# A change to a kernel

A Trainium2 kernel in Tile. Each change is traced through the code before it is run; then its result is given, and at the end why.

## The inputs

From the reference program:

~~~python
D_MODEL = 1024
BATCH = 1
SEQ = 512
DEPTH = 1
HEAD_DIM = 64
MIX_WIDTH = D_MODEL
N_HEADS_A = (MIX_WIDTH // 2) // HEAD_DIM
N_HEADS_B = (MIX_WIDTH // 2) // HEAD_DIM
D_NOPE = HEAD_DIM
D_ROPE = HEAD_DIM // 2
KV_RANK = 2 * HEAD_DIM
V_DIM = HEAD_DIM
IDX_HEADS = 8
IDX_DIM = HEAD_DIM
TOPK_MAX = 256
Q_BLOCK = 128
DILATED_PATTERNS = ((128, 1), (512, 4), (2048, 16))
CROSS_HEADS = 4
CROSS_HEAD_DIM = D_MODEL // CROSS_HEADS
MEM_TOKENS = 256
D_FF = 4 * D_MODEL
ROPE_THETA = 10000.0
NORM_EPS = 1e-6
IN_SIZES = (N_HEADS_A * D_NOPE,
            N_HEADS_A * D_ROPE,
            KV_RANK,
            D_ROPE,
            IDX_HEADS * IDX_DIM,
            IDX_DIM,
            IDX_HEADS,
            3 * N_HEADS_B * HEAD_DIM)
IN_COLS = 512 + 256 + 128 + 32 + 512 + 64 + 8 + 1536 if D_MODEL == 1024 else int(np.sum(IN_SIZES))
DEPTH_2 = 2
GRID_W = 64
CTX_LEN = 256
MIX_WIDTH_2 = D_MODEL
S5_WIDTH = (3 * MIX_WIDTH_2) // 4
S5_H = 16
S5_P = 64
CONV_K = 3
def setup_inputs(seed=0):
    out = dict(first_inputs(seed))
    for name, value in second_inputs(seed + 1).items():
        if name != "x":
            out[name + "_2"] = value
    return out
def setup_inputs(seed=0):
    import zlib
    import numpy as np
    out = dict(_drawn_inputs(seed))
    spreads = {}
    factors = {'norm_mix_g': 3.369,
     'kv_norm_g': 8.0,
     'norm_cross_g': 8.0,
     'norm_mem_g': 8.0,
     'norm_mlp_g': 3.66,
     'norm_final_g': 3.396,
     'ctx_2': 64.0,
     'c_ctx_2': 64.0,
     'norm_g_2': 8.0,
     'ada_b_2': 3.788,
     's5_lam_re_2': 64.0,
     's5_lam_im_2': 38.976,
     's5_log_step_2': 55.712,
     's5_b_re_2': 48.64,
     's5_b_im_2': 45.264,
     's5_c_re_2': 51.76,
     's5_c_im_2': 54.728,
     's5_d_2': 7.582,
     's5_glu_w_2': 2.945,
     's5_glu_b_2': 42.579,
     'pool_scale_2': 40.98,
     'final_g_2': 7.983}
    for name, (base, spread) in spreads.items():
        noise = np.random.default_rng([zlib.crc32(name.encode()), seed]).standard_normal(out[name].shape)
        drawn = base * np.exp(spread * noise) if base else spread * noise
        out[name] = __import__('jax').numpy.asarray(drawn.astype(out[name].dtype))
    for name, factor in factors.items():
        out[name] = (out[name] * factor).astype(out[name].dtype)
    return out
~~~

## The kernel

This version passes the check below. Parts that the changes do not touch are left out, as marked.

~~~python
import math
from itertools import chain
import numpy as np
import concourse.bass as bass
import concourse.tile as tile
from concourse import bacc, mybir
from concourse._compat import with_exitstack
from concourse.bass_utils import run_bass_kernel_spmd
from concourse.masks import make_identity
F32 = mybir.dt.float32
F32R = mybir.dt.float32r
AF = mybir.ActivationFunctionType
OP = mybir.AluOpType
AX = mybir.AxisListType
PSUM = bass.MemoryType.PSUM
S = 512
# ... lines 17 to 20 left out
def shape_constants():
# ... lines 22 to 56 left out
    for g, win in enumerate((2, 4, 8, 16)):
        m = np.zeros((S, S))
        for q in range(S):
            lo, hi = max(q - win // 2, 0), min(q + win // 2, S)
# ... lines 61 to 68 left out
class Net:
# ... lines 70 to 75 left out
    def setup(self):
# ... lines 77 to 83 left out
        self.ps = P("ps", 1, space=PSUM)
# ... lines 85 to 93 left out
    def b8(self, name, shape, dtype=F32, pool=None):
        return (pool or self.big).tile(list(shape), dtype, tag="b8", name=self.nm(name))
    def wload(self, src, nk, cols, tile=None, parts=1):
# ... lines 97 to 104 left out
        for j in range(parts):
            u = slice(j * nk // parts, (j + 1) * nk // parts)
# ... lines 107 to 112 left out
            for k in range(u.start, u.stop, m):
                k = slice(k, min(k + m, u.stop))
# ... lines 115 to 117 left out
    def bank(self, tag, bufs):
        return self.ps.tile([128, 512], F32, tag=tag, bufs=bufs, name=self.nm(tag))
    def mm(self):
        return self.bank("mm", 3)
    def trp(self):
        return self.bank("tr", 2)
# ... lines 124 to 137 left out
    def mm3(self, out, ks, first=True, final=True):
        nc = self.nc
        n = len(ks)
        for i, ((lh, ll), (rh, rl)) in enumerate(ks):
# ... lines 142 to 159 left out
    def tok(self, hT, w, i, c, evac):
        wh, wl = w
        n = wh.shape[2]
        p = self.mm()[:, :n]
        t = slice(i * 128, i * 128 + 128)
        self.mm3(p, [((h[:, t], l[:, t]), (wh[:, k], wl[:, k])) for k, (h, l) in enumerate(hT)])
        self.flush()
        evac(i, c, n, p)
    def gemm_ch(self, hT, W, cols, evac, first=0, ready=()):
# ... lines 169 to 172 left out
        for g, parts in groups:
            ws = [ready[n] if n < len(ready) else self.wload(W, nk, cols[n]) for n in g]
            self.step()
            for q in range(parts):
                t = slice(q * nt // parts, (q + 1) * nt // parts)
                for n, (wh, wl) in zip(g, ws):
                    for m in range(wh.shape[2] // 128):
                        p = self.mm()[:, :nt // parts]
                        u = slice(m * 128, m * 128 + 128)
                        self.mm3(p, [((wh[:, k, u], wl[:, k, u]), (h[:, t], l[:, t])) for k, (h, l) in enumerate(hT)])
                        self.flush()
                        evac(cols[n][0] + m * 128, t, p)
    def gemm_wide(self, hT, W, cols, evac, blocks=range(NB), then=None, ready=(), hold=False):
# ... lines 186 to 190 left out
        def part(p, i, q, w):
            t = slice(i * 128, i * 128 + 128)
# ... lines 193 to 195 left out
        for c in cols:
            n = c[1] - c[0]
            if then and c is cols[-1]:
                ws = [load(c, q) for q in range(2)]
                self.step()
                for i in blocks:
                    p = self.mm()[:, :n]
# ... lines 203 to 207 left out
            ps = {}
            for q in range(2):
                w = load(c, q)
                self.step()
                for i in blocks:
                    if q == 0:
                        ps[i] = (self.bank("pv", 1) if i == 3 else self.mm())[:, :n]
                    part(ps[i], i, q, w)
                    if q == 1:
                        evac(i, c[0], n, ps[i])
        if then and not hold:
            self.flush(True)
    def row(self, ap, dst, queue=None):
        (queue or self.nc.gpsimd).dma_start(dst, bass.AP(tensor=ap.tensor, offset=ap.offset, ap=[[0, 128], [1, dst.shape[1]]]))
        return dst
# ... lines 223 to 230 left out
    def new_T(self, what, nk=8, nt=S, pool=None):
        per = 2048 // nt
        g = [(self.b8(what + "h", (128, per, nt), F32R, pool), self.b8(what + "l", (128, per, nt), F32R, pool))
             for _ in range(nk // per)]
        return g, [(h[:, k], l[:, k]) for h, l in g for k in range(per)]
    def to_T(self, h, parts, i, perm=False):
        nc = self.nc
        t = slice(i * 128, i * 128 + 128)
        per = parts[0][0].shape[1]
        nk = per * len(parts)
        for k0 in range(0, nk, 4):
            p = self.trp().rearrange("p (k t) -> p k t", t=128)
            for k in range(4):
                nc.tensor.transpose(p[:, k], h[:, (k0 + k) * 128:(k0 + k + 1) * 128], self.ident)
            hi, lo = parts[k0 // per]
            k = k0 % per
# ... lines 247 to 266 left out
    def rope(self, src, dst, cos, sin, nh, d):
# ... lines 268 to 276 left out
        nc.vector.tensor_add(dst, a, b)
# ... lines 278 to 281 left out
    def tr(self, srcs, dst, vec=False):
# ... lines 283 to 285 left out
        for k, s in enumerate(srcs):
            nc.tensor.transpose(p[:m, k], s, self.ident)
        if vec:
            nc.vector.tensor_copy(dst, p[:m])
        else:
            nc.scalar.activation(dst, p[:m], AF.Copy)
    def proj(self):
# ... lines 293 to 295 left out
        ts = [slice(i * 128, i * 128 + 128) for i in range(NB)]
# ... lines 297 to 314 left out
        self.kaT = [self.b8("kaT", (128, 4, 512)) for _ in range(2)]
        self.qaT = [self.b8("qaT", (128, 4, 512)) for _ in range(2)]
        self.kbT = self.b8("kbT", (128, 4, 512), pool=self.big2)
        self.qbT = self.b8("qbT", (128, 4, 512), pool=self.big2)
        self.va = self.b8("va", (128, NB, 512), pool=self.big2)
        self.vb = self.b8("vb", (128, NB, 512), pool=self.big2)
        qk = [self.b8("qk", (128, 16, 128), F32R) for _ in range(2)]
# ... lines 322 to 352 left out
        def e_idx(i, c, n, p):
# ... lines 354 to 359 left out
            def late():
# ... lines 361 to 363 left out
                for b in range(2):
                    u, v = slice(64 * b, 64 * b + 64), slice(64 - 64 * b, 128 - 64 * b)
# ... lines 366 to 381 left out
        def e_b(dst, base):
            def f(i, c, n, p):
# ... lines 384 to 387 left out
                self.after(1, lambda: self.tr([t[:, :128], t[:, 128:]], dst[:, h0 // 2:h0 // 2 + 2, ts[i]], vec=bool(i % 2)))
# ... lines 389 to 402 left out
        for a in range(4):
            p = self.mm()
# ... lines 405 to 408 left out
        for i in range(NB):
            p = self.mm()
            nc.tensor.matmul(p, ckvT[:, ts[i]], wuv.rearrange("p h v -> p (h v)"), start=True, stop=True)
            nc.scalar.activation(self.va[:, i], p, AF.Copy)
        def e_qr(i, c, n, p):
            t = self.t4k("qr")[:, :256]
            self.rope(R3(sbuf(p, n), 32), R3(t, 32), c32[i], s32[i], 8, 32)
            def late():
# ... lines 417 to 419 left out
                for k in range(2):
                    for q in range(4):
                        dst, src = self.qaT[k][64:96, q, ts[i]], pp[q * 32:q * 32 + 32, k]
                        if q % 2:
                            nc.vector.tensor_copy(dst, src)
                        else:
                            nc.scalar.activation(dst, src, AF.Copy)
# ... lines 427 to 436 left out
    def index(self, i, qi, acc):
# ... lines 438 to 440 left out
        for h in range(8):
            p = self.bank("sc", 2)[:, :w]
# ... lines 443 to 469 left out
    def attend(self, i, kind):
        nc = self.nc
        w = (i + 1) * 128
        ts = slice(i * 128, i * 128 + 128)
        o = []
        def weights(hp):
            es = []
            for b in range(2):
                h = 2 * hp + b
                p = self.bank("sc", 2)[:, :w]
                u = slice(64 * b, 64 * b + 64)
# ... lines 481 to 488 left out
        def turn(es):
            pt = self.t4k("pt")
            for b, e in enumerate(es):
# ... lines 492 to 494 left out
                dst = pt[:, b * 512:b * 512 + w]
                if b:
                    nc.vector.tensor_copy(dst, pp[:, :w])
                else:
                    nc.scalar.activation(dst, pp[:, :w], AF.Copy)
            return pt
        def values(hp, pt):
            if hp == 0:
                o.append(self.bank("pv", 1).rearrange("p (h t) -> p h t", t=128))
# ... lines 504 to 530 left out
    def mem_path(self):
        nc, A = self.nc, self.A
        self.kcT = [self.b8("kcT", (128, 8, 256), F32R, self.big2) for _ in range(2)]
        self.vc = self.b8("vc", (128, 2, 1024), pool=self.big2)
# ... lines 535 to 539 left out
    def cross(self):
# ... lines 541 to 552 left out
        op.append((self.b8("och", (128, 4, 512), F32R, self.big2), self.b8("ocl", (128, 4, 512), F32R)))
# ... lines 554 to 557 left out
        def weights(i, h):
            ts = slice(i * 128, i * 128 + 128)
            p = self.bank("sc", 2)[:, :256]
# ... lines 561 to 569 left out
        def values(i, h, pt):
            ts = slice(i * 128, i * 128 + 128)
            if h % 2 == 0:
                o[0] = self.bank("pv", 1).rearrange("p (k t) -> p k t", t=128)
# ... lines 574 to 594 left out
        self.up0 = self.wload(A["w_up"][0], 8, (0, 256), tile=self.b8)
# ... lines 596 to 635 left out
    def ada(self):
# ... lines 637 to 647 left out
        for g in range(6):
# ... lines 649 to 671 left out
            def late(g=g, part=part, vs=vs, acc=acc, bt=bt, gt=gt):
                n = 64 * len(vs)
                p = self.bank("sc", 2)
                for v in vs:
                    for q in range(2):
                        u = slice(64 * v + 32 * q, 64 * v + 32 * q + 32)
                        nc.tensor.matmul(p[u], ones, acc[v][:, q * 512:q * 512 + 512], start=True, stop=True,
                                         tile_position=(0, u.start))
# ... lines 680 to 688 left out
    def chunk_major(self, p, UC, m0, n):
        nc = self.nc
        for m in range(128 // n):
            dst = UC[:n, :, m0 + m]
            src = p[m * n:(m + 1) * n].rearrange("p (g h) -> p g h", h=16)
            if m % 2:
                nc.vector.tensor_copy(dst, src)
            else:
                nc.scalar.activation(dst, src, AF.Copy)
# ... lines 698 to 705 left out
    def s5_inputs(self, hT, w, u, ctx):
        nc = self.nc
        n, nb = (32, 2) if ctx else (64, NB)
        UC = self.b8("UC", (128, 16, 8, 16))
# ... lines 710 to 725 left out
        V = nc.vector
# ... lines 727 to 736 left out
        V.tensor_scalar(n, n, 127.0, 8388608.0, op0=OP.add, op1=OP.mult)
        i = r.bitcast(mybir.dt.int32)
        V.tensor_copy(i, n)
        two = i.bitcast(F32)
# ... lines 741 to 743 left out
    def s5_load(self):
# ... lines 745 to 748 left out
        for r, ap in enumerate((A["s5_b_re_2"], A["s5_b_im_2"])):
# ... lines 750 to 755 left out
        for r, ap in enumerate((A["s5_c_re_2"], A["s5_c_im_2"])):
            yield
            for q0 in (0, 3):
                t = self.ptile("c")
# ... lines 760 to 765 left out
                    nc.tensor.transpose(p[:, q * 128:(q + 1) * 128], t[:, q * 128:(q + 1) * 128], self.ident)
                nc.scalar.activation(cp[:, r, q0 * 128:q0 * 128 + 384], p, AF.Copy, scale=(-1.0 if r else 1.0))
        self.ds = ds = self.pp.tile([128, 12], F32, tag="ds", bufs=1, name="ds")
        nc.vector.memset(ds, 0.0)
        dap = A["s5_d_2"]
        for q in range(4):
            for o in range(3):
                nc.sync.dma_start(ds[32 * q:32 * q + 16, o * 4:(o + 1) * 4],
                                  bass.AP(tensor=dap.tensor, offset=dap.offset + o * 256 + (q % 2) * 128 + (q // 2) * 16,
                                          ap=[[1, 16], [32, 4]]))
    def s5_tables(self):
        nc, A = self.nc, self.A
        V = nc.vector
        N = 48
        lre, lim, st, x1, x2, x3, x4, nr, ni, sn, s2, e1, kr, ki, den, dr = [
            t[:N, k * 128:(k + 1) * 128] for t in [self.ptile("tab") for _ in range(4)] for k in range(4)]
        for ap, dst in ((A["s5_lam_re_2"], lre), (A["s5_lam_im_2"], lim)):
            for q in range(6):
                nc.sync.dma_start(dst[q * 8:(q + 1) * 8].rearrange("l (g p) -> l g p", g=2),
                                    bass.AP(tensor=ap.tensor, offset=ap.offset + 1024 * q, ap=[[64, 8], [512, 2], [1, 64]]))
        ap = A["s5_log_step_2"]
        for q in range(6):
            nc.sync.dma_start(st[q * 8:(q + 1) * 8, 0:2],
                                bass.AP(tensor=ap.tensor, offset=ap.offset + 16 * q, ap=[[1, 8], [8, 2]]))
        V.tensor_copy(st[:, 2:4], self.exp(st[:, 0:2], [t[:, 0:2] for t in (x1, x2, x3, x4)], False))
        sb = st[:, 2:4][:, :, None].to_broadcast([N, 2, 64])
        R = lambda t: t.rearrange("p (g q) -> p g q", g=2)
        th = s2
        V.tensor_mul(R(th), R(lim), sb)
        V.tensor_mul(R(kr), R(lre), sb)
        yield
        V.tensor_copy(e1, self.exp(kr, (x1, x2, x3, x4), True))
        V.tensor_scalar(x1, th, 1.0 / (2 * math.pi), 12582912.0, op0=OP.mult, op1=OP.add)
        V.tensor_scalar(x1, x1, -12582912.0, None, op0=OP.add)
        c1, c2 = 6.28125, 0.0019340515136718750
        c3 = 2 * math.pi - c1 - c2
        for c in (c1, c2, c3):
            V.scalar_tensor_tensor(th, x1, -c, th, op0=OP.mult, op1=OP.add)
        V.tensor_scalar(th, th, -3.1415925, 3.1415925, op0=OP.max, op1=OP.min)
        nc.scalar.activation(sn, th, AF.Sin)
        nc.scalar.activation(x2, th, AF.Sin, scale=0.5)
        V.tensor_mul(x2, x2, x2)
        V.tensor_scalar(x2, x2, -2.0, None, op0=OP.mult)
        yield
        V.scalar_tensor_tensor(x3, x2, 1.0, e1, op0=OP.add, op1=OP.mult)
        V.tensor_add(nr, x3, x2)
        V.scalar_tensor_tensor(ni, e1, 1.0, sn, op0=OP.add, op1=OP.mult)
        V.tensor_mul(den, lre, lre)
        V.tensor_mul(dr, lim, lim)
        V.tensor_add(den, den, dr)
        V.reciprocal(dr, den)
        V.tensor_mul(kr, nr, lre)
        V.tensor_mul(x3, ni, lim)
        V.tensor_add(kr, kr, x3)
        V.tensor_mul(kr, kr, dr)
        V.tensor_mul(ki, ni, lre)
        V.tensor_mul(x3, nr, lim)
        V.tensor_sub(ki, ki, x3)
        V.tensor_mul(ki, ki, dr)
        V.tensor_scalar(nr, nr, 1.0, None, op0=OP.add)
        p = self.trp()
        for k, t in enumerate((nr, ni, kr, ki)):
            nc.tensor.transpose(p[:, k * 48:(k + 1) * 48], t, self.ident[:N, :N])
        yield
        pw = self.pp.tile([128, 864], F32, tag="pw", bufs=1, name="pw")[:, :864].rearrange("p (r e n) -> p r e n", r=2, e=9)
        kap = self.pp.tile([128, 2, 48], F32, tag="kap", bufs=1, name="kap")
        V.memset(pw[:, 0, 0], 1.0)
        V.memset(pw[:, 1, 0], 0.0)
        V.tensor_copy(pw[:, :, 1], p[:, :96].rearrange("p (r n) -> p r n", r=2))
        V.tensor_copy(kap, p[:, 96:192].rearrange("p (r n) -> p r n", r=2))
        t = self.ptile("pow")
        for n, e in ((1, 1), (2, 2), (4, 4)):
            src, by = pw[:, :, 1:1 + n], pw[:, :, e:e + 1].to_broadcast([128, 2, n, 48])
            w = n * 48
            u, v = [t[:, q * 192:q * 192 + w].rearrange("p (n g) -> p n g", n=n) for q in range(2)]
            V.tensor_mul(u, src[:, 0], by[:, 0])
            V.tensor_mul(v, src[:, 1], by[:, 1])
            V.tensor_sub(pw[:, 0, e + 1:e + 1 + n], u, v)
            V.tensor_mul(u, src[:, 0], by[:, 1])
            V.tensor_mul(v, src[:, 1], by[:, 0])
# ... lines 846 to 858 stand in the diff
            V.tensor_mul(a, re, re)
            V.tensor_mul(x, im, im)
            V.tensor_sub(a, a, x)
            V.scalar_tensor_tensor(c, re, 2.0, im, op0=OP.mult, op1=OP.mult)
            V.tensor_scalar(b, c, -1.0, None, op0=OP.mult)
            re, im = a, c
        return pw, kap
    def s5_matrices(self, pw, kap):
        nc, A = self.nc, self.A
        V = nc.vector
        self.WinD = self.dram.tile([128, 24, 2, 2, 128], F32, name="WinD")
        self.ED = self.dram.tile([128, 24, 2, 2, 128], F32, name="ED")
        self.WD = self.dram.tile([48, 16, 240], F32, name="WD")
        pp = self.ptile
        bb, cp = self.bb, self.cp
        v3 = lambda t: t[:, :384].rearrange("p (n h) -> p n h", h=16)
        for q0 in (0, 3):
            b0, b1 = [v3(bb[:, r, q0 * 128:]) for r in range(2)]
            t0, t1 = v3(pp("tmp")), v3(pp("tmp"))
            kb = [kap[:, r, q0 * 8:q0 * 8 + 24, None].to_broadcast([128, 24, 16]) for r in range(2)]
            V.tensor_mul(t0, b1, kb[1])
            V.tensor_mul(t1, b0, kb[1])
            V.tensor_mul(b0, b0, kb[0])
            V.tensor_mul(b1, b1, kb[0])
            V.tensor_sub(b0, b0, t0)
            V.tensor_add(b1, b1, t1)
        yield
        z0 = self.pp.tile([128, 12, 16], F32, tag="z0", bufs=1, name="z0")
        ds = self.ds
        for q in range(4):
            u = slice(32 * q, 32 * q + 32)
            V.tensor_mul(z0[u], self.ident[u, None, 32 * q:32 * q + 16].to_broadcast([32, 12, 16]),
                         ds[u, :, None].to_broadcast([32, 12, 16]))
        def cmul(e0, step, b, q, l0, n, minus):
            add, sub = (V.tensor_sub, V.tensor_add) if minus else (V.tensor_add, V.tensor_sub)
            lam, B, dst = [], [], []
            c0 = q * 8 + l0
            for r in range(2):
                a = pw[:, r, :, c0:c0 + 4].rearrange("p e l -> p l e")
                a = a[:, :, e0:e0 + n] if step > 0 else a[:, :, e0 - n + 1:e0 + 1][:, :, ::-1]
                lam.append(a[:, :, :, None].to_broadcast([128, 4, n, 16]))
                a = b[:, r, c0 * 16:c0 * 16 + 64].rearrange("p (l h) -> p l h", h=16)
                B.append(a[:, :, None, :].to_broadcast([128, 4, n, 16]))
            for im in range(2):
                o, t = [pp("cm")[:, :4 * n * 16].rearrange("p (l k h) -> p l k h", k=n, h=16) for _ in range(2)]
                V.tensor_mul(o, lam[0], B[im])
                V.tensor_mul(t, lam[1], B[1 - im])
                (sub if im else add)(o, o, t)
                dst.append(o)
            return dst
        for d in (1, 0):
            for o in range(3):
                q = 3 * d + o
                for l0 in (0, 4):
                    gl = slice(o * 8 + l0, o * 8 + l0 + 4)
                    w4 = cmul(0 if d else 7, 1 if d else -1, bb, q, l0, 8, True)
                    e4 = cmul(8 if d else 0, -1 if d else 1, cp, q, l0, 9, False)
                    yield
                    for r, w in enumerate(w4):
                        st = pp("wst")[:, :512]
                        p = self.trp()
                        for l in range(4):
                            nc.tensor.transpose(p[:, l * 128:(l + 1) * 128], w[:, l].rearrange("p k h -> p (k h)"), self.ident)
                        nc.scalar.activation(st, p, AF.Copy)
# ... lines 923 to 929 stand in the diff
                            for s in range(4):
                                g = s % 2
                                l = 2 * m + s // 2
                                u = slice(64 * g, 64 * g + 64)
                                n0 = (q * 8 + l0 + l) * 16
                                nc.tensor.matmul(p[32 * s:32 * s + 32, m], bb[u, r, n0:n0 + 32],
                                                 e4[r][u, l, 1 - k0:9 - k0].rearrange("p k h -> p (k h)"),
                                                 start=(r == 0), stop=(r == 1), tile_position=(64 * g, 32 * s))
                    st = pp("lag")[:, :256].rearrange("p (l n) -> p l n", l=2)
                    nc.scalar.activation(st, p, AF.Copy)
                    zl = slice(o * 4 + l0 // 2, o * 4 + l0 // 2 + 2)
                    if d:
                        V.tensor_add(z0[:, zl], p[:, :, 112:], z0[:, zl])
                    else:
                        V.tensor_add(st[:, :, 0:16], p[:, :, 0:16], z0[:, zl])
                    n0, n1 = (0, 112) if d else (112, 240)
                    for s in range(4):
                        g0 = o * 16 + (s % 2) * 8 + l0 + s // 2
                        nc.sync.dma_start(self.WD[g0:g0 + 3:2, :, n0:n1].rearrange("l h n -> h l n"),
                                          st[32 * s:32 * s + 16, :, :n1 - n0])
    def vectors(self):
        nc, A = self.nc, self.A
        t = self.t4k("vecs")[:32, :128]
        nc.gpsimd.dma_start(t[0:12], A["conv_w_2"][0].rearrange("k (a p) -> (k a) p", p=128))
        nc.gpsimd.dma_start(t[12:16], A["pool_scale_2"].rearrange("o (a p) -> (o a) p", p=128))
        nc.gpsimd.dma_start(t[16:22], A["s5_glu_b_2"].rearrange("o (a p) -> (o a) p", p=128))
        p = self.trp()
        nc.tensor.transpose(p[:, :22], t[:22], self.ident[:22, :22])
        v = self.const.tile([128, 22], F32, name="vecs")
        nc.vector.tensor_copy(v, p[:, :22])
        self.conv_w, self.pool_s, self.glu_b = v[:, 0:12], v[:, 12:16], v[:, 16:22]
    def prep(self):
        with self.tc.tile_pool(name="pp", bufs=7) as self.pp:
            yield from self.s5_load()
            tables = yield from self.s5_tables()
            yield
            yield
            yield from self.s5_matrices(*tables)
    def ptile(self, name):
        return self.pp.tile([128, 576], F32, tag="pp", name=self.nm(name))
    def nat(self, src, hi, lo):
        f = lambda a: a.rearrange("p (c k) -> p k c", k=8)
        return src.rearrange("p (k c) -> p k c", k=8), f(hi), f(lo)
    def gated(self, gate):
        nc = self.nc
        def f(i, c, n, p):
            t = self.t4k("gt")[:, :n]
            nc.vector.tensor_mul(t, p, gate[:, c:c + n])
            nc.vector.tensor_add(self.x[i][:, c:c + n], t, self.x[i][:, c:c + n])
        return f
    def even_in(self, aT, ws):
        nc, A = self.nc, self.A
        V = nc.vector
        W = A["even_w_in_2"][0]
        gf, G, shift = self.rows
        hp, hT = self.new_T("hl")
        def latent(i):
            x = self.x[i]
            r = self.rms(x, D, self.t4k("junk"))
            pos = self.t4k("pos")
            nc.sync.dma_start(pos, A["k_pos"][i * 128:(i + 1) * 128])
            V.scalar_tensor_tensor(x, x, r, gf, op0=OP.mult, op1=OP.mult)
            V.tensor_add(x, x, pos)
            self.norm_T(x, G, hp, i, shift, perm=True, wait=5)
        self.gemm_tok(aT, A["w_down"][0][7 * 512:], cols(0, D, 512), self.add_to_x, last=2, then=latent, hold=True)
        U = [self.b8("U", (128, 16, 128)) for _ in range(3)]
        ws = ws + [self.wload(W, 8, (512, 768))]
        for ctx, h in ((True, self.cT), (False, hT)):
            for w, u in zip(ws, U):
                self.s5_inputs(h, w, u, ctx)
            self.flush(True)
        return hT, U
    def even(self, hT, U, vpool):
        nc, A = self.nc, self.A
        V = nc.vector
        W = A["even_w_in_2"][0]
        St = vpool.tile([128, 96, 2, 2, 24], F32, name="St")
        fl = St.rearrange("p s d r g -> p (s d r g)")
        def steps(d, j0, dj, n, g0, gn, swap):
            a = ((95 - j0) * 96 + 48 if d else j0 * 96) + g0
            ap = [list(fl.ap[0]), [-96 * dj if d else 96 * dj, n], [-24 if swap else 24, 2], [1, gn]]
            return bass.AP(tensor=fl.tensor, offset=fl.offset + a + (24 if swap else 0), ap=ap)
        def tree(g0, gn):
            mt = [self.t4k("tree"), self.t4k("tree")]
            for lev in range(5):
                h = 1 << lev
                n = 16 // h
                for d in range(2):
                    m1, m2 = mt[d][:, :4 * n * gn].rearrange("p (k m r g) -> k p m r g", k=2, m=n, r=2)
                    to = lambda t: t.to_broadcast([128, n, 2, gn])
                    if lev:
                        P3 = self.s5P[:, lev - 1, :, d * 24 + g0:d * 24 + g0 + gn]
                        a, b = to(P3[:, None, 0:1]), to(P3[:, None, 1:3])
                    else:
                        a, b = [to(t[:, None, d, :, g0:g0 + gn]) for t in (self.s5A, self.s5B)]
                    dst = steps(d, 2 * h - 1, 2 * h, n, g0, gn, False)
                    V.tensor_mul(m1, a, steps(d, h - 1, 2 * h, n, g0, gn, False))
                    V.tensor_mul(m2, b, steps(d, h - 1, 2 * h, n, g0, gn, True))
                    V.tensor_add(m1, m1, dst)
                    V.tensor_add(dst, m1, m2)
        for gp in range(24):
            o, l = divmod(gp, 8)
            if gp % 2 == 0:
                win = self.t4k("win").rearrange("p (j d r n) -> p j d r n", j=2, d=2, r=2)
                nc.sync.dma_start(win, self.WinD[:, gp:gp + 2])
            p = self.bank("sc", 2)[:, :384].rearrange("p (r n) -> p r n", r=4)
# ... lines 1036 to 1042 stand in the diff
                V.tensor_copy(dst, p)
            else:
                nc.scalar.activation(dst, p, AF.Copy)
        tree(0, 16)
        tree(16, 8)
        def at(d, j, swap=False):
            a = (95 - j) * 96 + 48 if d else j * 96
            ap = [list(fl.ap[0]), [-24, 2] if swap else [24, 2], [1, 24]]
            return bass.AP(tensor=fl.tensor, offset=fl.offset + a + (24 if swap else 0), ap=ap)
        mt = self.const.tile([128, 192], F32, name="scan").rearrange("p (d m r g) -> d m p r g", d=2, m=2, r=2)
        with self.behind(3000):
            for j in range(32, 96):
                for d in range(2):
                    V.tensor_mul(mt[d][0], self.s5A[:, d], at(d, j - 1))
                for d in range(2):
                    V.tensor_mul(mt[d][1], self.s5B[:, d], at(d, j - 1, swap=True))
                for d in range(2):
                    V.tensor_add(mt[d][0], mt[d][0], at(d, j))
                for d in range(2):
                    V.tensor_add(at(d, j), mt[d][0], mt[d][1])
        sz = [self.b8("sz", (128, 4, 512)) for _ in range(2)]
        def e_z(c, ts, p):
            k = (c - D) // 128
            nc.scalar.activation(sz[k // 4][:, k % 4], p, AF.Silu)
        ub = [self.t4.tile([128, NB, 256], F32R, tag="t4", name=self.nm("ub")) for _ in range(2)]
        def e_ub(i, c, n, p):
            t = self.t4k("ubf")[:, :n]
            nc.scalar.activation(t, p, AF.Copy)
            self.split(t, ub[0][:, i], ub[1][:, i])
        self.gemm_tok(hT, W, [(768, 1024)], e_ub)
        zc = cols(D, 2 * D, 256)
        self.gemm_ch(hT, W, zc[3:] + zc[:3], e_z)
        Ts = []
        for o in range(3):
            T = self.b8("T", (128, 16, 128))
            for k in range(8):
                src = bass.AP(tensor=self.WD.tensor, offset=self.WD.offset + o * 16 * 3840 + (7 - k) * 16,
                              ap=[[240, 16], [3840, 16], [1, 128]])
                nc.sync.dma_start(T[k * 16:(k + 1) * 16], src)
            Ts.append(T)
        yf = [self.t4.tile([128, 2, 512], F32R, tag="t4", name=self.nm("yf")) for _ in range(2)]
        fw = self.t4k("fw")
        fb, cc = fw[:, 0:256].rearrange("p (m n) -> p m n", m=2), fw[:, 256:512]
        nc.gpsimd.memset(fb, 0.0)
        nc.gpsimd.dma_start(cc, A["k_chan"])
        for g in range(4):
            q = slice(64 * (g % 2), 64 * (g % 2) + 64)
            nc.gpsimd.dma_start(fb[q, g // 2, q], A["fnet_w_2"][0, g])
        p = self.trp()
        for tr in range(2):
            for m in range(2):
                k = 2 * tr + m
                nc.tensor.matmul(p[:, k * 128:(k + 1) * 128], cc[:, tr * 128:(tr + 1) * 128], fb[:, m], start=True, stop=True)
        w12 = fw[:, 512:1024]
        nc.scalar.activation(w12, p, AF.Copy)
        minus = fw[:, 256:512]
        nc.scalar.activation(minus, p[:, 256:], AF.Copy, scale=-1.0)
        pq = []
        for a, b in ((0, 258), (258, 514)):
            wh, wl = self.wload(A["k_dft"], 4, (a, b))
            t = self.t4k("pq")[:, :2 * (b - a)].rearrange("p (m n) -> p m n", m=2)
            for m in range(2):
                p = self.mm()[:, :b - a]
                u = slice(m * 128, m * 128 + 128)
                self.mm3(p, [((ub[0][:, i, u], ub[1][:, i, u]), (wh[:, i], wl[:, i])) for i in range(NB)])
                nc.scalar.activation(t[:, m], p, AF.Copy)
            pq.append(t)
        for m in range(2):
            u = slice(m * 128, m * 128 + 128)
            t = self.t4k("fy")[:, :512]
            tk = t.rearrange("p (k c) -> p k c", k=8)
            cp = lambda dst, src: nc.scalar.activation(dst, src, AF.Copy)
            p = self.mm()[:, :258]
            nc.tensor.matmul(p, w12[:, u], pq[0][:, m], start=True, stop=False)
            nc.tensor.matmul(p[:, :256], w12[:, 256:][:, u], pq[1][:, m], start=False, stop=True)
            cp(tk[:, :, 0:32], p[:, :256].rearrange("p (k c) -> p k c", k=8))
            cp(t[:, 32:33], p[:, 256:257])
            p = self.mm()[:, :256]
            nc.tensor.matmul(p, w12[:, u], pq[0][:, m, :256], start=True, stop=False)
            nc.tensor.matmul(p, minus[:, u], pq[1][:, m], start=False, stop=True)
            cp(tk[:, 1:, 32:][:, ::-1, ::-1], p[:, 32:].rearrange("p (k c) -> p k c", k=7))
            cp(t[:, 33:64][:, ::-1], p[:, 1:32])
            V.tensor_mul(t, t, sz[1][:, 2 + m])
            self.split(*self.nat(t, yf[0][:, m], yf[1][:, m]))
        YCs = []
        for o, T in enumerate(Ts):
            YCs.append(self.t4k("YC").rearrange("p (k l h) -> p k l h", k=8, h=16))
            for l0 in (0, 4):
                p = self.bank("sc", 2).rearrange("p (l n) -> p l n", l=4)
                for l in range(4):
                    for g in range(2):
                        k = 8 * g + l0 + l
                        nc.tensor.matmul(p[64 * g:64 * g + 64, l], U[o][:, k, 32:96], T[:, k], start=True, stop=True)
                nc.scalar.activation(YCs[o][:, :, l0:l0 + 4].rearrange("p k l h -> p l k h"),
                                     p.rearrange("p l (k h) -> p l k h", h=16), AF.Copy)
        gate = self.row(self.adaD[0, 2 * D:3 * D], self.t4k("gate"))
        self.gemm_tok([(yf[0][:, m], yf[1][:, m]) for m in range(2)], A["even_w_out_2"][0][768:], cols(0, D, 512), self.gated(gate))
        ga = []
        for o in range(3):
# ... lines 1142 to 1160 stand in the diff
            ga.append(self.t4k("ga"))
            def late(g_o=ga[o], YC=YC):
                for k0 in (0, 4):
                    p = self.trp()
                    for k in range(4):
                        nc.tensor.transpose(p[:, k * 128:(k + 1) * 128], YC[:, k0 + k].rearrange("p l h -> p (l h)"), self.ident)
                    nc.scalar.activation(g_o.rearrange("p (g k c) -> p k g c", g=2, k=8)[:, k0:k0 + 4],
                                         p.rearrange("p (k g c) -> p k g c", k=4, g=2), AF.Gelu_apprx_tanh)
            self.after(1, late)
        self.flush()
        gT = []
        (gh, gl), = self.new_T("ga", nk=4)[0]
        gh2, gl2 = [self.t4.tile([128, 2, 512], F32R, tag="t4", name=self.nm("ga")) for _ in range(2)]
        for o, (hi, lo) in enumerate(((gh[:, 0:2], gl[:, 0:2]), (gh[:, 2:4], gl[:, 2:4]), (gh2, gl2))):
            self.split(ga[o].rearrange("p (g t) -> p g t", g=2), hi, lo)
            gT += [(hi[:, g], lo[:, g]) for g in range(2)]
            for k in (2 * o, 2 * o + 1):
                z = sz[k // 4][:, k % 4]
                V.tensor_mul(z, z, ga[o][:, (k % 2) * 512:(k % 2) * 512 + 512])
        yp, yT = self.new_T("y", nk=8)
        def e_glu(c, ts, p):
            k = c // 128
            t = self.t4k("sg")[:, :512]
            nc.scalar.activation(t, p, AF.Sigmoid, bias=self.glu_b[:, k:k + 1])
            V.tensor_mul(t, t, sz[k // 4][:, k % 4])
            hi, lo = yp[k // 4]
            self.split(*self.nat(t, hi[:, k % 4], lo[:, k % 4]))
        self.gemm_ch(gT, A["s5_glu_w_2"][0], cols(0, 768, 256), e_glu)
        return yT[:6], gate
    def odd(self, ye, gate, big3):
        nc, A = self.nc, self.A
        V = nc.vector
        W = A["odd_w_in_2"][0]
        ws = [self.wload(W[:512], 4, (0, 512), tile=lambda *a: self.b8(*a, pool=big3))]
        G, shift = self.ada_rows(0, 1)
        hp, hT = self.new_T("h2")
        self.gemm_wide(ye, A["even_w_out_2"][0][:768], cols(0, D, 512), self.gated(gate),
                       then=lambda i: self.norm_T(self.x[i], G, hp, i, shift, wait=2))
        u = self.b8("pu", (128, NB, 512), pool=big3)
        def e_u(i, c, n, p):
            nc.scalar.activation(u[:, i, c:c + n], p, AF.Copy)
        self.gemm_wide(hT, W, [(0, 512)], e_u, ready=ws)
        sz = [self.b8("sz", (128, 4, 512), pool=big3 if k else None) for k in range(2)]
        def e_z(c, ts, p):
            k = (c - 2048) // 128
            nc.scalar.activation(sz[k // 4][:, k % 4], p, AF.Silu)
        self.gemm_ch(hT, W, cols(2048, 3072, 256), e_z)
        yp, yT = self.new_T("y2", nk=4)
        yp2, yT2 = self.new_T("y2", nk=4, pool=big3)
        pw = self.t4k("poolw")[:, :512].rearrange("p (g n) -> p g n", g=4)
        nc.gpsimd.dma_start(pw, A["pool_w_2"][0].rearrange("g c d -> c g d"))
        for g in range(4):
            kp = self.t4k("band")[:, :576].rearrange("p (i n) -> p i n", i=NB)
            nc.gpsimd.dma_start(kp, A["k_pool"].rearrange("p (i g n) -> p i g n", i=NB, g=4)[:, :, g])
            p = self.mm()
            for i in range(NB):
                c0, c1 = max(i * 128 - 8, 0), min(i * 128 + 136, S)
                o = c0 - (i * 128 - 8)
                nc.tensor.matmul(p[:, c0:c1], u[:, i, g * 128:(g + 1) * 128], kp[:, i, o:o + c1 - c0],
                                 start=(i == 0), stop=(i == NB - 1), skip_group_check=True)
            t = self.t4k("pool")
            nc.scalar.activation(t[:, :512], p, AF.Copy)
            self.flush()
            def late(g=g, t=t):
                p = self.mm()
                nc.tensor.matmul(p, pw[:, g], t[:, :512], start=True, stop=True)
                V.scalar_tensor_tensor(t[:, 512:], p, self.pool_s[:, g:g + 1], sz[0][:, g], op0=OP.mult, op1=OP.mult)
                self.split(t[:, 512:], yp[0][0][:, g], yp[0][1][:, g])
            self.after(1, late)
        cg = self.b8("cg", (128, 4, 512))
        cv = self.b8("cv", (128, 4, 512))
        def e_c(c, ts, p):
            nc.scalar.activation(cg[:, c // 128 - 4], p, AF.Copy)
        def e_x(c, ts, p):
            k = c // 128 - 8
            t = self.t4k("conv")
            o = cv[:, k]
            V.memset(t[:, 0:1], 0.0)
            V.memset(t[:, 513:514], 0.0)
            V.tensor_mul(t[:, 1:513], p, cg[:, k])
            w = lambda j: self.conv_w[:, 4 * j + k:4 * j + k + 1]
            nc.scalar.activation(o, t[:, 1:513], AF.Copy, scale=w(1))
# ... lines 1243 to 1256 left out
    def finish(self, i, g):
# ... lines 1258 to 1261 left out
        for k, u in enumerate((slice(0, 512), slice(512, D))):
# ... lines 1263 to 1266 left out
        for u in (slice(0, 512), slice(512, D)):
            nc.vector.scalar_tensor_tensor(t[:, u], x[:, u], r, g[:, u], op0=OP.mult, op1=OP.mult)
            nc.sync.dma_start(self.A["out"][0, i * 128:(i + 1) * 128, u], t[:, u])
    def run(self):
# ... lines 1271 to 1279 left out
        with tc.tile_pool(name="st", bufs=1) as vpool:
# ... lines 1281 to 1303 left out
~~~

## The check

Each version is built for the chip and then run in the instruction-level simulator with its race detector on. The run must end, and the outputs must be finite and agree with the reference within bounds. A version can fail by a data race, a semaphore race, a deadlock, NaN or inf, wrong values, a read of memory that it has not written, or a refusal by the build. The simulator fills memory that was never written with NaN and refuses most reads of bytes that still belong to an earlier tile. Tile gives a tile its slot at its first write; tiles of one tag take their slots in the order in which the code first writes them, while other ready work may be reordered; a deadlock over slots is found when the kernel is built.

## Change 1, to the kernel above

~~~diff
--- before.py
+++ after.py
@@ -846,13 +846,17 @@
             V.tensor_add(pw[:, 1, e + 1:e + 1 + n], u, v)
         self.s5A = self.const.tile([128, 2, 2, 24], F32, name="s5A")
         self.s5B = self.const.tile([128, 2, 2, 24], F32, name="s5B")
-        l8 = pw[:, :, 8].rearrange("p r (d g) -> p r d g", d=2)
+        sw = self.ptile("sw")[:, :96].rearrange("p (r n) -> p r n", r=2)
+        V.tensor_copy(sw[:, :, 0::2], pw[:, :, 8, 0::2])
+        for u, v in ((slice(0, 64), slice(64, 128)), (slice(64, 128), slice(0, 64))):
+            V.tensor_copy(sw[u, :, 1::2], pw[v, :, 8, 1::2])
+        l8 = sw.rearrange("p r (d g) -> p r d g", d=2)
         for r in range(2):
             V.tensor_copy(self.s5A[:, :, r], l8[:, 0])
         V.tensor_scalar(self.s5B[:, :, 0], l8[:, 1], -1.0, None, op0=OP.mult)
         V.tensor_copy(self.s5B[:, :, 1], l8[:, 1])
         self.s5P = self.t4k("s5P")[:, :576].rearrange("p (j r n) -> p j r n", j=4, r=3)
-        re, im = pw[:, 0, 8], pw[:, 1, 8]
+        re, im = sw[:, 0], sw[:, 1]
         x = t[:, :48]
         for j in range(4):
             a, b, c = (self.s5P[:, j, k] for k in range(3))
@@ -923,7 +927,10 @@
                         nc.sync.dma_start(self.WinD[:, gl, d, r], st.rearrange("p (l n) -> p l n", n=128))
                     k0 = 0 if d else 1
                     for r in range(2):
-                        nc.sync.dma_start(self.ED[:, gl, d, r], e4[r][:, :, k0:k0 + 8].rearrange("p l k h -> p l (k h)"))
+                        e = e4[r][:, :, k0:k0 + 8].rearrange("p l k h -> p l (k h)")
+                        nc.sync.dma_start(self.ED[:, gl.start:gl.stop:2, d, r], e[:, 0::2])
+                        for u, v in ((slice(0, 64), slice(64, 128)), (slice(64, 128), slice(0, 64))):
+                            nc.sync.dma_start(self.ED[u, gl.start + 1:gl.stop:2, d, r], e[v, 1::2])
                     p = self.bank("sc", 2)[:, :256].rearrange("p (l n) -> p l n", l=2)
                     for m in range(2):
                         for r in range(2):
@@ -1036,7 +1043,8 @@
             for d in range(2):
                 for r in range(2):
                     for g in range(2):
-                        nc.tensor.matmul(p[64 * g:64 * g + 64, 2 * d + r], win[:, gp % 2, d, r, 64 * g:64 * g + 64],
+                        u = 64 * (g ^ gp % 2)
+                        nc.tensor.matmul(p[u:u + 64, 2 * d + r], win[:, gp % 2, d, r, 64 * g:64 * g + 64],
                                          U[o][:, 8 * g + l, 32 * d:32 * d + 96], start=True, stop=True)
             dst = St[:, :, :, :, gp].rearrange("p s d r -> p (d r) s")
             if gp % 2 and gp < 16:
@@ -1142,19 +1150,18 @@
             YC = YCs[o]
             for l0 in (0, 4):
                 p = self.bank("sc", 2).rearrange("p (l n) -> p l n", l=4)
-                for j in range(4):
-                    l = l0 + j
-                    gp = o * 8 + l
-                    if j == 0:
-                        E = self.b8("E", (128, 4, 2, 2, 128))
-                        nc.sync.dma_start(E, self.ED[:, gp:gp + 4])
+                E = self.b8("E", (128, 4, 2, 2, 128))
+                nc.sync.dma_start(E, self.ED[:, o * 8 + l0:o * 8 + l0 + 4])
+                for j0 in (0, 2):
                     for d in range(2):
                         s0 = 1 if d else 31
                         for r in range(2):
-                            for g in range(2):
-                                q = slice(64 * g, 64 * g + 64)
-                                nc.tensor.matmul(p[q, j], St[q, s0:s0 + 64, d, r, gp], E[q, j, d, r],
-                                                 start=(d == 0 and r == 0), stop=(d == 1 and r == 1))
+                            for j in (j0, j0 + 1):
+                                for g in range(2):
+                                    q = slice(64 * (g ^ j % 2), 64 * (g ^ j % 2) + 64)
+                                    nc.tensor.matmul(p[64 * g:64 * g + 64, j], St[q, s0:s0 + 64, d, r, o * 8 + l0 + j], E[q, j, d, r],
+                                                     start=(d == 0 and r == 0), stop=(d == 1 and r == 1),
+                                                     tile_position=(q.start, 64 * g), skip_group_check=True)
                 dst = YC[:, :, l0:l0 + 4].rearrange("p k l h -> p l k h")
                 V.tensor_add(dst, p.rearrange("p l (k h) -> p l k h", h=16), dst)
             self.flush()
~~~

### Trace

1. The diff, hunk by hunk.
   - `s5_tables`: new `sw` tile of tag "pp", [128, 2, 48]. It copies power 8 of `pw`, with the partition halves exchanged at odd n; `l8`, `re` and `im` now come from `sw`.
   - `s5_matrices`: the store to `ED` is split into even groups straight and odd groups with halves exchanged.
   - `even`, input matmuls: output half `u = 64 * (g ^ gp % 2)` in a "sc" bank.
   - `even`, output: one `E` load per `l0`. Matmuls are reordered to d, r, j, g within pairs of j, with operand half `q` exchanged at odd j, an explicit `tile_position`, and `skip_group_check=True`.

2. Does `sw` get a slot and full bytes? The pool is `bufs=7`. `s5_tables` takes four "tab" tiles, then "pow", then `sw`, six in all. In bytes, `sw` covers r = 0, 1 and n = 0..47. The first copy writes n = 0, 2, ..., 46 on 128 partitions. The two half copies write n = 1, 3, ..., 47 on partitions 0-63 and then 64-127. Every element is written before `self.s5A` is copied from it.

3. Are the half-crossing copies legal? `V.tensor_copy(sw[u, :, 1::2], pw[v, :, 8, 1::2])` has one SBUF input starting at partition 64 or 0, and an output starting at the other. The copy has no second input, so the hang rule for two SBUF inputs in different quadrants has no subject here. `pw` at e = 8 was written by the `(4, 4)` pass, which fills e = 5..8. This closes.

4. Does parity survive the d, g split? n = d * 24 + gp and 24 is even, so n = 25 is gp = 1 with d = 1, odd in both counts. `s5P` is formed from `sw`, so its odd columns are exchanged too. The scan over `St` uses `s5A`, `s5B` and `s5P` lane by lane, and needs only that state and multiplier share a layout.

5. Does `St` take that layout? Gp = 0: g = 0 writes `p[0:64]`, g = 1 writes `p[64:128]`. Gp = 1: `g ^ gp % 2` parses as g ^ (gp % 2), so g = 0 writes `p[64:128]` and g = 1 writes `p[0:64]`. Gp = 23 is like gp = 1. Both halves of all four (d, r) column blocks are still written, one `start=True, stop=True` matmul each, so nothing accumulates. Operands start at partition 0 with K = 128. All 128 partitions are defined when the evacuation reads them, and odd gp are exchanged exactly like `sw`.

6. Is `ED` stored whole and in the same layout? With o = 0, l0 = 4, `gl` is 4..8. The even store covers 4 and 6 from e[:, 0] and e[:, 2]. The odd stores cover 5 and 7: partitions 0-63 from 64-127 of `e`, then the reverse. At o = 2, l0 = 4 the groups are 20, 22 and 21, 23. The group base is always even, so local parity equals gp parity. Shapes on both sides are [128 or 64, 2, 128]. The DMA has only step 1 in the partition dim. `ED` is a Tile DRAM tile, so the loads in `even` depend on all three stores.

7. Is the `E` load right? `self.ED[:, o * 8 + l0:o * 8 + l0 + 4]` equals the old `gp:gp + 4` at j = 0. The tile is [128, 4, 2, 2, 128], unchanged, and one is used per `l0` as before. For j = 1 and g = 0, q is 64:128. There `St` holds group g = 0 by step 5 and `E` holds g = 0 by step 6. For j = 3 and g = 1, q is 0:64, again matching. The operands pair correctly, and both start at `q.start`, which agrees with `tile_position=(q.start, 64 * g)`.

8. Does each accumulation in the bank keep its partial sum? The bank is `p` [128, 4, 128], one 2 KiB "sc" bank; j owns columns 128j to 128j + 127, g owns partitions 64g to 64g + 63. The old order finished all four (d, r) terms of j before j + 1 started. The new order for j0 = 0 runs:
   - d = 0, r = 0, j = 0, g = 0: `start` true, writes partitions 0-63, columns 0-127.
   - d = 0, r = 0, j = 0, g = 1: `start` true, partitions 64-127, same columns.
   - d = 0, r = 0, j = 1, g = 0: `start` true, partitions 0-63, columns 128-255.
   - d = 0, r = 0, j = 1, g = 1: `start` true, partitions 64-127.
   - d = 0, r = 1, j = 0, g = 0: `start` false, partitions 0-63, columns 0-127.
   
   The Trainium skill's PSUM page states that the first matmul of a group clears the written bits over the whole 2 KiB bank on the quadrants it writes, not only its own columns. So the third matmul clears the bits of columns 0-127 on partitions 0-63, and the fourth does so on 64-127. The fifth finds clear bits and overwrites: the d = 0, r = 0 term of j = 0 is lost.

9. Does any later trip mend or repeat this? The fifth matmul sets the bits again, and d = 1, r = 0 and 1 add. Group j = 0 ends with three of its four terms. Group j = 1 has no start after its own, so it keeps four. For j0 = 2, j = 3's start clears j = 2's bits in the same way. The starts of that pair also clear the bits of the finished j = 0 and 1, whose data stays. So j = 0 and j = 2 lose the real-part term of direction 0 in every `l0` and every o: half of the 24 group pairs. `skip_group_check=True` turns off the question about overlapping groups and does not keep the bits.

10. Is there also a bank conflict between PE tiles? The first matmul is tile (0, 0), the third is tile (64, 0), and both write partitions 0-63 of one bank. The PSUM page measures two TensorE writes from different row tiles of one tiling mode into one bank and quadrant as a collision, and queue order does not separate them. In `s5_matrices` each quadrant 32s always has row 64 * (s % 2), so that block never mixes rows. This is a second fault, whose appearance depends on overlap in time and on the simulator modelling it.

11. Do the lost terms reach the output? `V.tensor_add(dst, p..., dst)` adds the short sums to YC, which goes on through gelu and the glu into the gated update of x. The data are finite and written, so no NaN arises. One of four terms of the carried state is missing in half of the groups.

12. Weighing: the layout exchange in steps 2 to 7 is consistent. The lost partial sum in step 8 follows from issue order alone and is met on every schedule. The row-tile collision in step 10 is possible and ranks below it. The forecast is a run that ends with finite but wrong outputs, with a reported PSUM conflict as the less likely first sign.

Verdict before the run: it gives wrong values (chance of passing: 4 in 100).

### Result

The version failed with a data race.

~~~text
PsumBankConflict: PSUM bank conflict (core 0): PE WRITE(sc_1678_10872) and the earlier PE WRITE(sc_1678_10872) both use PSUM bank 5, partitions 0-31, and nothing orders them: the earlier instruction is PE instruction #5821 and engine PE is only synchronized with PE instructions through #5812. PSUM collision: two Tensor Engine matmuls from different row tiles (stationary operands at SBUF partitions 0 and 64, tiling mode 64x64) write the same PSUM bank quadrant (partitions 0-63 and 0-63) without ordering. The PE array runs different row tiles of one tiling mode concurrently; on trn2 this is NRT error 1004 (PSUM_COLLISION) at 4 or more fp32 columns per matmul and silently wrong sums at 1-2 columns.
Prior Instruction I-10875 :  PE Matmult wait:S[Activation_49]>=744 out=[dt.float32@sc_1678_10872_set:[[512, 64], [1, 128]]] in=[dt.float32@E_1679_10873_set:[[2048, 64], [1, 128]], dt.float32@St_9342_set+2976:[[9216, 64], [96, 64]]] start_tensor_calc=True stop_tensor_calc=False tile_size=(64, 64) tile_position=(0, 0) 
Current Instruction I-10877 :  PE Matmult out=[dt.float32@sc_1678_10872_set+128:[[512, 64], [1, 128]]] in=[dt.float32@E_1679_10873_set+131584:[[2048, 64], [1, 128]], dt.float32@St_9342_set+592801:[[9216, 64], [96, 64]]] start_tensor_calc=True stop_tensor_calc=False tile_size=(64, 64) tile_position=(64, 0) 
~~~

## Trying a fix

Step 10 found this fault. I-10875 has tile position (0, 0) and I-10877 has (64, 0), at `sc_1678_10872_set+128`: they are j = 0 and j = 1 with g = 0, both on partitions 0-63 of bank 5, unordered. Each row tile needs its own bank.

~~~diff
--- before.py
+++ after.py
@@ -1150,5 +1150,5 @@
             YC = YCs[o]
             for l0 in (0, 4):
-                p = self.bank("sc", 2).rearrange("p (l n) -> p l n", l=4)
+                ps = [self.bank("sc", 2)[:, :256].rearrange("p (l n) -> p l n", l=2) for _ in range(2)]
                 E = self.b8("E", (128, 4, 2, 2, 128))
                 nc.sync.dma_start(E, self.ED[:, o * 8 + l0:o * 8 + l0 + 4])
@@ -1160,9 +1160,10 @@
                                 for g in range(2):
                                     q = slice(64 * (g ^ j % 2), 64 * (g ^ j % 2) + 64)
-                                    nc.tensor.matmul(p[64 * g:64 * g + 64, j], St[q, s0:s0 + 64, d, r, o * 8 + l0 + j], E[q, j, d, r],
+                                    nc.tensor.matmul(ps[j % 2][64 * g:64 * g + 64, j // 2], St[q, s0:s0 + 64, d, r, o * 8 + l0 + j], E[q, j, d, r],
                                                      start=(d == 0 and r == 0), stop=(d == 1 and r == 1),
-                                                     tile_position=(q.start, 64 * g), skip_group_check=True)
-                dst = YC[:, :, l0:l0 + 4].rearrange("p k l h -> p l k h")
-                V.tensor_add(dst, p.rearrange("p l (k h) -> p l k h", h=16), dst)
+                                                     tile_position=(q.start, 64 * g))
+                for b, p in enumerate(ps):
+                    dst = YC[:, :, l0 + b:l0 + 4:2].rearrange("p k l h -> p l k h")
+                    V.tensor_add(dst, p.rearrange("p l (k h) -> p l k h", h=16), dst)
             self.flush()
             ga.append(self.t4k("ga"))
~~~

With one bank per parity of j, each bank half is written from one row tile only, and j = 0 finishes its four terms before j = 2 starts in that bank, so the sums of step 8 survive too. The pair takes both "sc" slots; the PSUM total stays at eight banks. The next pair waits for the two additions, which depend on nothing later. The group check is on again; it or the strided evacuation could still object. Chance of passing: 86 in 100.

The patched version passed the check.

The run confirms that one bank per parity of j removes the unordered writes, with the group check back on; the patched version was not run on a chip. The sentence "Each row tile needs its own bank" asks too much: each of the two patched banks still takes both row tiles, one on partitions 0-63 and the other on 64-127. What must not be shared unordered is a bank and quadrant. The patch cures the fault and keeps the exchanged layout and the order within pairs of j. It gives up an overlap: one l0 holds both "sc" slots, so the next must wait for an addition before its matmuls write either bank. The printed code shows no other place to mend.

## Why change 1 failed

The deciding rule, in the message and on the Trainium skill's PSUM page, is that two row tiles of one tiling mode may not write one bank and quadrant unordered. The older order used `q` for both operand and output, so each quadrant saw one row tile.

The fault is real on trn2: the message and the page give error 1004 at 4 or more fp32 columns, and these matmuls write 128.

The trace in hindsight. Step 10 reached the real pair but called it something "whose appearance depends on overlap in time", and step 12 ranked it second. Step 12's forecast of a run that ends with wrong values was false: the run was stopped at the conflict. The detector asks for an order and not for an observed overlap. The two writes stand in the issue order with one matmul between them and no wait, before the fifth matmul of step 8.

Step 8's rule agrees with the PSUM page, and its order of starts is right for one bank. Step 9's consequence follows from that rule, but the lost terms of the failing version were not run to an output. The patched version still opens j = 0 and then j = 2 in `ps[0]`, but only after j = 0 has all four terms, so no open group is cleared and the loss that step 8 describes is removed too.

To carry over. When matmuls are reordered or their operand halves exchanged, list for each PSUM bank and quadrant the row tile of every writer; two different row tiles of one tiling mode with nothing ordering them fail before any value is compared.
